# A change to a kernel

A Trainium2 kernel in raw Bass. Each change is traced through the code before it is run; then its result is given, and at the end why.

## The inputs

From the reference program:

~~~python
D_MODEL = 1024
BATCH = 1
SEQ = 256
DEPTH = 2
GLA_HEADS = 4
GLA_VW = D_MODEL // 2
GLA_DV = GLA_VW // GLA_HEADS
GLA_KW = GLA_VW // 2
GLA_DK = GLA_KW // GLA_HEADS
GLA_LORA = 16
GLA_TAU = 16.0
GLA_CHUNK = 64
RWKV_W = D_MODEL - GLA_VW
RWKV_HEAD = 64
RWKV_HEADS = RWKV_W // RWKV_HEAD
RWKV_W_LORA = 32
RWKV_A_LORA = 32
RWKV_G_LORA = 96
RWKV_LNX_EPS = 64e-5
ATT_HEADS = 8
ATT_HEAD = D_MODEL // ATT_HEADS
IDX_HEADS = 8
IDX_DIM = 64
TOPK_MAX = 256
Q_BLOCK = 128
ROPE_THETA = 10000.0
NEG = -1e30
PEER_HEADS = 8
PEER_DKEY = 128
PEER_NKEYS = 128
PEER_N_EXPERTS = PEER_NKEYS * PEER_NKEYS
PEER_TOPK = 16
PEER_TOKEN_BLOCK = 128
DN_ALPHA = (2 * DEPTH) ** 0.25
DN_BETA = (8 * DEPTH) ** -0.25
LN_EPS = 1e-5
N_EVEN = (DEPTH + 1) // 2
N_ODD = DEPTH // 2
GLA_SPLITS = (GLA_KW, GLA_KW, GLA_VW, GLA_VW, GLA_LORA)
RWKV_SPLITS = (RWKV_W, RWKV_W, RWKV_W, RWKV_W_LORA, RWKV_A_LORA, RWKV_G_LORA)
GLA_IN = sum(GLA_SPLITS)
RWKV_IN = sum(RWKV_SPLITS)
F32 = jnp.float32
def setup_inputs(seed=0):
    out = dict(first_inputs(seed))
    for name, value in second_inputs(seed + 1).items():
        if name != "x":
            out[name + "_2"] = value
    return out
def setup_inputs(seed=0):
    import zlib
    import numpy as np
    out = dict(_drawn_inputs(seed))
    spreads = {}
    factors = {'gla_a_b': 3.246,
     'rwkv_w2': 8.0,
     'rwkv_lnx_b': 2.705,
     'norm_mix_g_2': 3.392,
     'conv_b_2': 11.827,
     'conv_ln_g_2': 18.013,
     'conv_ln_b_2': 16.28,
     'hgrn_onorm_g_2': 8.0,
     'norm_xa_g_2': 8.0,
     'norm_mem_g_2': 7.655,
     'router_group_b_2': 64.0,
     'router_expert_b_2': 43.904,
     'final_norm_g_2': 7.858,
     'norm_ffn_g_2': 8.0,
     'router_group_w_2': 3.857,
     'router_expert_w_2': 3.713,
     'moe_w_gate_2': 3.492,
     'moe_w_up_2': 3.306,
     'moe_w_down_2': 3.3}
    for name, (base, spread) in spreads.items():
        noise = np.random.default_rng([zlib.crc32(name.encode()), seed]).standard_normal(out[name].shape)
        drawn = base * np.exp(spread * noise) if base else spread * noise
        out[name] = jnp.asarray(drawn.astype(out[name].dtype))
    for name, factor in factors.items():
        out[name] = (out[name] * factor).astype(out[name].dtype)
    return out
~~~

## The kernel

This version passes the check below. Parts that the changes do not touch are left out, as marked.

~~~python
from contextlib import ExitStack
import numpy as np
import concourse.bass as bass
from concourse import mybir
ALU = mybir.AluOpType
ACT = mybir.ActivationFunctionType
AXX = mybir.AxisListType.X
F32 = mybir.dt.float32
U32 = mybir.dt.uint32
I32 = mybir.dt.int32
F32R = mybir.dt.float32r
P = 128
T = 256
# ... lines 14 to 26 left out
NKEYS = 128
# ... lines 28 to 32 left out
JC = 2
TG = 32
JG = 8
PEER_SLOTS = NKEYS // JC
# ... lines 37 to 111 left out
def two_blocks(nc, x, mem, consts, cols, rows, small, subk, wfix, peer, moe, gtab, ctab, kvtab, out):
    ring_at = -(-nc.sbuf_base // 32) * 32
    ring = nc.alloc_sbuf_tensor("ring", [P, NSLOT, SLOT], F32)
# ... lines 115 to 131 left out
    htab = nc.dram_tensor("hidden_table", (P, NKEYS * T), F32).ap()
# ... lines 133 to 176 left out
    def S(name):
        if name not in sems:
            sems[name] = nc.alloc_semaphore(name)
        return sems[name]
# ... lines 181 to 887 left out
    g_out = [A(4096 * n, NKEYS, TG) for n in range(2)]
    ohI = [A(10240 + 1024 * n, 8, P) for n in range(2)]
    ohJ = [A(12288 + 1024 * n, 8, P) for n in range(2)]
    h_out = [ring[:, 1, 2048 * n:2048 * n + 2048].rearrange("p (j t) -> p j t", j=JG) for n in range(2)]
    g_in = [A(2048 * n, T // TG, JG, TG) for n in range(2)]
    h_in = [A(4096 + 2048 * n, JG, T) for n in range(2)]
# ... lines 894 to 951 left out
    GROUPS = T // 8
    SHARE = TG // 8
    BLOCK = JG // JC
# ... lines 955 to 957 left out
    def groups_at(l, c):
        first, many = GATES_FROM[l], GATES_TO - GATES_FROM[l]
        return [g for g in range(GROUPS) if first + g * many // GROUPS == c]
    half_full = [S(f"half{h}_loaded") for h in range(2 * NSLOT)]
    g_stored = [S(f"g_stored{q}") for q in range(2)]
    h_stored = [S(f"h_stored{q}") for q in range(2)]
# ... lines 964 to 980 left out
    def peer_tensor(pe, l):
# ... lines 982 to 1005 left out
        hb, gb = PEER_SLOTS * l, GROUPS * l
        def experts_h(c):
            if c >= 2:
                pe.wait_ge(S("h_gelu"), hb + c - 1)
            for j in range(JC):
                m = JC * (hb + c) + j
                pe.wait_ge(S("w1_lo"), m + 1)
                for k in range(KD):
                    last = three_passes(pe, ps[:, c % 2, j * T:(j + 1) * T],
                                        (u_hi[m % NB][:, k, :], u_lo[m % NB][:, k, :]),
                                        (xT_hi[:, k, :], xT_lo[:, k, :]), k == 0, k == KD - 1)
                last.then_inc(S("h_mm"), 1)
        def turn_slots():
            pe.wait_ge(S("slots_ready"), 2 * l + 1)
            for n, src in enumerate((slotI, slotJ, slotG)):
                for tt in range(TT):
                    o = (2 * (n % 2) + tt) * P
                    last = pe.transpose(ps[:, 6 + n // 2, o:o + P], src[:, tt, :], ident)
            last.then_inc(S("slots_mm"), 1)
        def gates(g):
            pe.wait_ge(S("g_onehot"), gb + g + 1)
            pe.wait_ge(S("g_gated"), gb + g + 1)
            if g >= 2:
                pe.wait_ge(S("g_ev"), gb + g - 1)
            u = g % 2
            for t in range(8):
                last = pe.matmul(ps[:, 2 + 2 * u + t // 4, t % 4 * P:(t % 4 + 1) * P], ohI[u][:, t, :],
                                 ohJ[u][:, t, :], start=True, stop=True)
            last.then_inc(S("g_mm"), 1)
        def experts_y(c):
            pe.wait_ge(S("coef"), hb + c + 1)
            for j in range(JC):
                m = JC * (hb + c) + j
                pe.wait_ge(S("w2_lo"), m + 1)
                for tt in range(TT):
                    q = slice(tt * P, (tt + 1) * P)
                    for h in range(2):
                        d = slice(512 * h, 512 * h + 512)
                        last = three_passes(pe, bank(4 + 2 * tt + h), (coef_hi[c % 2][:, j, q], coef_lo[c % 2][:, j, q]),
                                            (v_hi[m % NB][:, d], v_lo[m % NB][:, d]),
                                            c == 0 and j == 0, c == PEER_SLOTS - 1 and j == JC - 1)
                last.then_inc(S("y_mm"), 1)
        pe.wait_ge(S("psc_ev"), 8 * l + 8)
        pe.wait_ge(S("x_split"), l + 1)
        for c in range(PEER_SLOTS):
            experts_h(c)
            if c == SLOTS_AT[l]:
                turn_slots()
            for g in groups_at(l, c):
                gates(g)
        pe.wait_ge(S("g_ev"), gb + GROUPS)
        for c in range(PEER_SLOTS):
            experts_y(c)
    def peer_scalar(act, l):
        hb, gb = PEER_SLOTS * l, GROUPS * l
        def round_x():
            act.wait_ge(S("rows_taken"), ROWS_T[f"xtp{l}"] + 4)
            act.copy(xT_hi, xT[:, :, :]).then_inc(S("x_hi"), 1)
        if l == 0:
            round_x()
        for g in range(4):
            act.wait_ge(S("pq_mm"), 4 * l + g + 1)
            act.copy(qTp[:, 2 * g:2 * g + 2, :], bank(4 + g, 2, T)).then_inc(S("pq_ev"), 1)
        if l == 1:
            std_on_scalar(act, "nm", rsm_m)
        for b in range(8):
            tt, c, h4 = b // 4, b // 2 % 2, b % 2
            act.wait_ge(S("psc_mm"), 8 * l + b + 1)
            act.copy(s_sb[:, tt, 8 * c + 4 * h4:8 * c + 4 * h4 + 4, :], bank(b, 4, P)).then_inc(S("psc_ev"), 1)
        if l == 1:
            memory_scalar(act)
            round_x()
        def split_u(c, j):
            m = JC * (hb + c) + j
            if j == 0:
                act.wait_ge(*u_loaded(l, c))
            if c >= 2:
                act.wait_ge(S("h_mm"), m - NB + 1)
            act.copy(u_hi[m % NB], u_raw(c, j)).then_inc(S("w1_hi"), 1)
        def gelu(c):
            q = c // BLOCK
            act.wait_ge(S("h_mm"), JC * (hb + c + 1))
            if c % BLOCK == 0 and q >= 2:
# ... lines 1089 to 1098 stand in the diff
            if g % SHARE == 0 and c >= 2:
                act.wait_ge(g_stored[c % 2], 16 * (4 * l + c // 2))
# ... lines 1101 to 1109 stand in the diff
                act.wait_ge(*v_loaded(l, c))
            if c == 1:
                act.wait_ge(S("h_mm"), JC * (hb + PEER_SLOTS))
            if c >= 2:
                act.wait_ge(S("y_mm"), m - NB + 1)
            act.copy(v_hi[m % NB], v_raw(c, j)).then_inc(S("w2_hi"), 1)
        def round_coef(c):
            act.wait_ge(S("coef_full"), hb + c + 1)
            if c == 1:
                act.wait_ge(S("h_mm"), JC * (hb + PEER_SLOTS))
            if c >= 2:
                act.wait_ge(S("y_mm"), JC * (hb + c - 1))
            at = c % BLOCK * JC
            act.copy(coef_hi[c % 2], h_in[c // BLOCK % 2][:, at:at + JC, :]).then_inc(S("coef_hi"), 1)
        for c in range(2):
            for j in range(JC):
                split_u(c, j)
        for c in range(PEER_SLOTS):
            if c + 2 < PEER_SLOTS:
                split_u(c + 2, 0)
            if c == PEER_SLOTS - 1:
                split_v(0, 0)
                round_coef(0)
                split_v(0, 1)
            gelu(c)
            if c + 2 < PEER_SLOTS:
                split_u(c + 2, 1)
            if c == EXP_AT[l]:
                act.wait_ge(S("gate_in"), l + 1)
                act.activation(bv, bv, ACT.Exp).then_inc(S("gate_exp"), 1)
            for g in groups_at(l, c):
                take_gates(g)
        for c in range(1, PEER_SLOTS):
            split_v(c, 0)
            round_coef(c)
            split_v(c, 1)
        std_on_scalar(act, f"lnf{l}", lnst2[:, :, 14:15])
    def peer_vector(dve, l):
        hb, gb = PEER_SLOTS * l, GROUPS * l
        take_transposed(dve, xT, f"xtp{l}")
        done, spent, paced = 0, 0, False
        def split_x():
            dve.wait_ge(S("x_hi"), l + 1)
            if l == 1:
                dve.wait_ge(S("kv_stored"), 32)
            dve.tensor_tensor(xT_lo, xT[:, :, :], xT_hi.bitcast(F32), ALU.subtract).then_inc(S("x_split"), 1)
        def residue_u():
            nonlocal done
            for j in range(JC):
                m = JC * (hb + done) + j
                dve.wait_ge(S("w1_hi"), m + 1)
                dve.tensor_tensor(u_lo[m % NB], u_raw(done, j), u_hi[m % NB].bitcast(F32), ALU.subtract)\
                   .then_inc(S("w1_lo"), 1)
            done += 1
        def between(work):
            nonlocal spent
            spent += work
            if paced and spent >= 24:
                residue_u()
                spent = 0
        def top16(src, vals, idx, n, work):
            for r in range(2):
                q = slice(8 * r, 8 * r + 8)
                for i in range(n):
                    last = dve.max(vals[:, i, q], src(i))
                    between(work)
                link(last)
                for i in range(n):
                    last = dve.max_index(idx[:, i, q], vals[:, i, q], src(i))
                    between(work)
                if r == 0:
                    link(last)
                    for i in range(n):
                        last = dve.match_replace(src(i), vals[:, i, q], src(i), TAKEN)
                        between(work)
                link(last)
        if l == 1:
            memory_vector(dve)
        else:
            split_x()
# ... lines 1190 to 1235 left out
        dve.wait_ge(S("slots_mm"), l + 1)
        dve.tensor_copy(arena[:, 16384:16896], bank(6))
        dve.tensor_copy(GT, ps[:, 7, 0:T]).then_inc(S("slots_ready"), 1)
        dve.wait_ge(S("slots_ready"), 2 * l + 2)
        def one_hots(g):
            u, t8 = g % 2, slice(8 * g, 8 * g + 8)
            if g >= 2:
                dve.wait_ge(S("g_mm"), gb + g - 1)
            dve.tensor_tensor(ohJ[u], over(K("iota"), 1, 8), along(JT[:, t8], P), ALU.is_equal).then_inc(S("g_j"), 1)
            dve.tensor_tensor(ohI[u], over(K("iota"), 1, 8), along(IT[:, t8], P), ALU.is_equal).then_inc(S("g_onehot"), 1)
        for c in range(PEER_SLOTS):
            for g in groups_at(l, c):
                while done < min(c + 2, PEER_SLOTS):
                    residue_u()
                one_hots(g)
        while done < PEER_SLOTS:
            residue_u()
        def product(c):
            b = c // BLOCK
            if c % BLOCK == 0:
                dve.wait_ge(block_in[b % 2], 32 * (8 * l + b // 2 + 1))
            at = c % BLOCK * JC
            h_ = h_in[b % 2][:, at:at + JC, :].rearrange("p j (c t) -> p j c t", t=TG)
            dve.tensor_tensor(h_, h_, g_in[b % 2][:, :, at:at + JC, :].rearrange("p c j t -> p j c t"), ALU.mult)\
               .then_inc(S("coef_full"), 1)
        def residue_v(c, j):
            m = JC * (hb + c) + j
            dve.wait_ge(S("w2_hi"), m + 1)
            dve.tensor_tensor(v_lo[m % NB], v_raw(c, j), v_hi[m % NB].bitcast(F32), ALU.subtract).then_inc(S("w2_lo"), 1)
        def residue_coef(c):
            at = c % BLOCK * JC
            dve.wait_ge(S("coef_hi"), hb + c + 1)
            dve.tensor_tensor(coef_lo[c % 2], h_in[c // BLOCK % 2][:, at:at + JC, :], coef_hi[c % 2].bitcast(F32),
                              ALU.subtract).then_inc(S("coef"), 1)
        for c in range(PEER_SLOTS):
            product(c)
            residue_v(c, 0)
            residue_coef(c)
            residue_v(c, 1)
        dve.wait_ge(S("y_mm"), JC * PEER_SLOTS * (l + 1))
        for tt in range(TT):
            for h in range(2):
                xs = xtok[:, tt, 512 * h:512 * h + 512]
                last = dve.scalar_tensor_tensor(xs, xs, ALPHA, bank(4 + 2 * tt + h), ALU.mult, ALU.add)
        link(last)
        layer_norm_rows(dve, f"lnf{l}", TT, lambda i: xtok[:, i, :], D, LN_EPS, lnst2)
        dve.wait_ge(S("lnrow_in"), 32 * l + 32)
        link(dve.tensor_tensor(xtok[:, :, :], xtok[:, :, :], over(lnrow[:, 0, :], 1, TT), ALU.mult))
        link(dve.tensor_tensor(xtok[:, :, :], xtok[:, :, :], over(lnrow[:, 1, :], 1, TT), ALU.add))
        dve.sem_inc(S("x_ready"), 1)
    def load_peer(sp, l):
        hb, gb = PEER_SLOTS * l, GROUPS * l
        def load_u(c):
            if c >= 4:
                sp.wait_ge(S("w1_lo"), JC * (hb + c - 3))
            elif c % 2 == 0:
                last = before_peer[l]
                name, count = used[at_seq[last - (last - (3, 0)[c // 2]) % NSLOT]]
                sp.wait_ge(S(name), count)
            sp.dma_start(half_slot(c % 4), peer[hb + c, :, 0:2048]).then_inc(half_full[c % 4], 16)
        def load_v(c):
            if c >= 8:
                sp.wait_ge(S("w2_lo"), JC * (hb + c - 7))
            elif c < 4:
                sp.wait_ge(S("w1_lo"), JC * (hb + PEER_SLOTS - 4 + c + 1))
            elif c < 6:
                for q in range(2):
                    sp.wait_ge(h_stored[q], 16 * (8 * l + 8))
            else:
                sp.wait_ge(S("h_mm"), JC * (hb + PEER_SLOTS))
            sp.dma_start(half_slot(c % 8), peer[hb + c, :, 2048:4096]).then_inc(half_full[c % 8], 16)
        def load_block(b):
            q = b % 2
            if b >= 2:
                sp.wait_ge(S("coef"), hb + BLOCK * (b - 1))
            else:
                for n in range(2):
                    sp.wait_ge(g_stored[n], 16 * (4 * l + 4))
            sp.wait_ge(h_stored[q], 16 * (8 * l + b // 2 + 1))
            sp.dma_start(g_in[q].rearrange("p c j t -> p c (j t)"),
# ... lines 1316 to 1327 stand in the diff
            if c + 8 < PEER_SLOTS:
                load_v(c + 8)
            if c % BLOCK == BLOCK - 1 and c // BLOCK + 2 < PEER_SLOTS // BLOCK:
                load_block(c // BLOCK + 2)
    def select_pool(pool, l):
        tv5 = tv.rearrange("p (a c h) k -> p a c h k", a=TT, c=2)
        tif5 = tif.rearrange("p (a c h) k -> p a c h k", a=TT, c=2)
        for tt in range(TT):
            pool.wait_ge(S("keys_best"), TT * l + tt + 1)
            for h in range(8):
                last = pool.tensor_tensor(cand[:, tt, h, :].rearrange("p (a b) -> p a b", a=TOPK),
                                          along(tv5[:, tt, 0, h, :], TOPK), over(tv5[:, tt, 1, h, :], 1, TOPK), ALU.add)
            last.then_inc(S("sums"), 1)
        for n in range(4):
            pool.wait_ge(S("key_marked"), 4 * l + n + 1)
            o4 = oneh[n % 2].rearrange("p (h k) a -> p h k a", h=8)
            pool.tensor_tensor(o4, o4, over(tif5[:, n // 2, n % 2], 2, TOPK), ALU.mult).then_inc(S("key_picked"), 1)
    def gate_one_hots(pool, l):
        gb = GROUPS * l
        pool.wait_ge(S("slots_ready"), 2 * l + 2)
        for g in range(GROUPS):
            u = g % 2
            pool.wait_ge(S("g_j"), gb + g + 1)
            pool.tensor_tensor(ohJ[u], ohJ[u], along(GT[:, 8 * g:8 * g + 8], P), ALU.mult).then_inc(S("g_gated"), 1)
    q_raw, qi_raw, kv_raw = A(0, TT, D), A(2048, TT, 512), A(3072, TT, 328)
    q_rot, rotA, rotB = A(3776, TT, D), A(5824, D), A(6848, D)
    qT, qi_rot, qiT = A(7872, 8, T), A(9920, TT, 512), A(10944, 4, T)
    k_rot, kT, ki_rot, kiT = A(11968, TT, P), A(12224, T), A(12480, TT, P), A(12736, T)
    wis = A(12992, TT, 8)
    relu_s = A(13008, TT * 8, T)
    score, selm, negm = A(17104, TT, T), A(17616, TT, T), A(18128, TT, T)
    logit, pT = A(18640, 8, T), A(20688, 2, 8 * P)
    m8, hmax, hsum = A(22736, TT, 8), A(22752, 8), A(22760, 8)
    oT = A(0, 8, T)
    lnst3 = A(22800, TT, 16)
    def odd_tensor(pe):
        pe.wait_ge(S("x_ready"), 2)
        pe_transpose_tokens(pe, xtok, "xto")
        pe.wait_ge(S("rows_taken"), ROWS_T["xto"] + 4)
        for n, (name, w) in enumerate((("oqi", 512), ("okv", 328), ("oq0", 512), ("oq1", 512))):
            chunk_wait(pe, SEQ[name])
            for tt in range(TT):
                last = pe_tokens(pe, slot(name, w), 0, w, xT, tt, 2 * ((n + 2) % 4) + tt)
            last.then_inc(S("odd_tensor"), 1)
        pe.wait_ge(S("odd_vector"), ODD_DVE["oi_rot"])
        for tt in range(TT):
            for i in range(4):
                o = (2 * (i % 2) + tt) * P
                last = pe.transpose(ps[:, 4 + i // 2, o:o + P], qi_rot[:, tt, i * P:(i + 1) * P], ident)
        for n, src in enumerate((k_rot, ki_rot)):
            for tt in range(TT):
                o = (2 * n + tt) * P
                last = pe.transpose(ps[:, 6, o:o + P], src[:, tt, :], ident)
        last.then_inc(S("odd_tensor"), 1)
        pe.wait_ge(S("odd_vector"), ODD_DVE["oi_ev"])
        pe.wait_ge(S("odd_scalar"), ODD_ACT["oin_ev"] + 3)
        for tt in range(TT):
            for p in range(2):
                q = slice(64 * p, 64 * p + 64)
                for i in range(4):
                    last = pe.matmul(ps[:, 4 * tt + 2 * p + i // 2, (i % 2) * T:(i % 2 + 1) * T],
                                     qiT[q, i, tt * P:(tt + 1) * P], kiT[q, :], start=True, stop=True)
            last.then_inc(S("odd_tensor"), 1)
        pe.wait_ge(S("odd_scalar"), ODD_ACT["os_ev"] + 1)
        pe.wait_ge(S("odd_vector"), ODD_DVE["oq_rot"])
        pe_transpose_tokens(pe, q_rot, "oqt")
        pe.wait_ge(S("rows_taken"), ROWS_T["oqt"] + 4)
        for tt in range(TT):
            for h in range(8):
                last = pe.matmul(ps[:, 4 * tt + h // 2, (h % 2) * T:(h % 2 + 1) * T], qT[:, h, tt * P:(tt + 1) * P], kT,
                                 start=True, stop=True)
            last.then_inc(S("odd_tensor"), 1)
        for tt in range(TT):
            pe.wait_ge(S("odd_vector"), ODD_DVE["op"] + 4 * tt)
            for st in range(tt + 1):
                for h in range(8):
                    last = pe.transpose(ps[:, 2 * st + h // 4, (h % 4) * P:(h % 4 + 1) * P],
                                        logit[:, h, st * P:(st + 1) * P], ident)
            last.then_inc(S("odd_tensor"), 1)
            pe.wait_ge(S("odd_vector"), ODD_DVE["opt_ev"] + 4 * tt)
# ... lines 1408 to 1554 left out
    def mix2_tensor(pe):
# ... lines 1556 to 1633 left out
        pe.wait_ge(S("h_out"), 1)
# ... lines 1635 to 1638 left out
        pe.wait_ge(S("h_out"), 2)
# ... lines 1640 to 1704 left out
    def mix2_vector(dve):
# ... lines 1706 to 1807 left out
        dve.tensor_tensor(o_h, o_h, gsil, ALU.mult).then_inc(S("h_out"), 1)
# ... lines 1809 to 1811 left out
        last.then_inc(S("h_out"), 1)
# ... lines 1813 to 1935 left out
    cnt, upto, before, over_, nth = (A(R_AT + 456 + 32 * n, 32) for n in range(5))
# ... lines 1937 to 2277 left out
    def load_moe(sp):
        base = SEQ["moe"]
        def load(n, of):
            s = (base + n) % NSLOT
            sp.dma_start(ring[:, s, :], of).then_inc(full[s], 16)
# ... lines 2283 to 2288 left out
        for n, (kind, b) in enumerate(CHUNKS):
            if n < NSLOT:
                name, count = used[at_seq[base + n - NSLOT]]
                sp.wait_ge(S(name), count)
            else:
                sp.wait_ge(S("mo_lo"), UNIT_NO[CHUNKS[n - NSLOT] + (3,)] + 1)
            if b == NEXP and not spare:
                sp.wait_ge(S("tables"), 1)
                spare += [sp.value_load(eq_i[0:1, q:q + 1], min_val=0, max_val=NEXP - 1) for q in range(3)]
# ... lines 2298 to 2301 left out
    def store(sp):
        sp.wait_ge(S("out_ready"), 1)
        sp.dma_start(out.rearrange("(a p) d -> p a d", p=P), fo).then_inc(S("stored"), 16)
        sp.wait_ge(S("stored"), 16)
    def load_fixed(sp, first, last):
        for n in range(first, last):
            peer_done = [l for l in range(2) if 0 <= n - after_peer[l] < NSLOT]
            for l in peer_done:
                sp.wait_ge(S("w2_lo"), JC * (PEER_SLOTS * l + PEER_SLOTS - 6 + 2 * (n - after_peer[l])))
            if n >= NSLOT and not peer_done:
                name, count = used[at_seq[n - NSLOT]]
                sp.wait_ge(S(name), count)
            name = at_seq[n]
            s = SMALL_CHUNK.get(name, SLOT)
            sp.dma_start(ring[:, n % NSLOT, 0:s], wfix[FIX.index(name), :, 0:s]).then_inc(full[n % NSLOT], 16)
    with block_ctx as block:
        @block.sync
        def _(sp):
            load_fixed(sp, 0, after_peer[0])
            load_peer(sp, 0)
            load_fixed(sp, after_peer[0], after_peer[1])
            load_peer(sp, 1)
            load_fixed(sp, after_peer[1], SEQ["moe"])
            load_moe(sp)
            store(sp)
# ... lines 2327 to 2372 left out
def kernel(**inputs):
# ... lines 2374 to 2424 left out
    peer = np.empty((2, PEER_SLOTS, P, SLOT), np.float32)
    u = g["peer_u"].reshape(2, NKEYS, PEER_SLOTS, JC, KD, P)
    peer[..., :SLOT // 2] = u.transpose(0, 2, 5, 3, 4, 1).reshape(2, PEER_SLOTS, P, SLOT // 2)
    v = g["peer_v"].reshape(2, NKEYS, PEER_SLOTS, JC, D)
    peer[..., SLOT // 2:] = v.transpose(0, 2, 1, 3, 4).reshape(2, PEER_SLOTS, P, SLOT // 2)
# ... lines 2430 to 2435 left out
    arrays = {"x": g["x"][0], "mem": g["mem_2"][0], "consts": shape_constants(),
              "cols": np.ascontiguousarray(colpack), "rows": np.ascontiguousarray(rowpack),
              "small": small, "subk": np.ascontiguousarray(subk), "wfix": wfix,
              "peer": peer.reshape(2 * PEER_SLOTS, P, SLOT), "moe": moe.reshape(NEXP * 3, P, SLOT)}
    nc = _bacc.Bacc("TRN2", target_bir_lowering=False, num_devices=1)
    aps = {n: nc.dram_tensor(f"in_{n}_dram", a.shape, F32, kind="ExternalInput").ap() for n, a in arrays.items()}
    gtab = nc.dram_tensor("gate_table", (T // TG, P, NKEYS * TG), F32).ap()
# ... lines 2443 to 2445 left out
    two_blocks(nc, out=out, gtab=gtab, ctab=ctab, kvtab=kvtab, **aps)
    r = _run(nc, [{f"in_{n}_dram": a for n, a in arrays.items()}], core_ids=[0])
    return r.results[0]["out_0_dram"].reshape(1, T, D)
~~~

## The check

Each version is built for the chip and then run in the instruction-level simulator with its race detector on. The run must end, and the outputs must be finite and agree with the reference within bounds. A version can fail by a data race, a semaphore race, a deadlock, NaN or inf, wrong values, a read of memory that it has not written, or a refusal by the build. The simulator fills memory that was never written with NaN and refuses most reads of bytes that still belong to an earlier tile.

## Change 1, to the kernel above

~~~diff
--- before.py
+++ after.py
@@ -1089,10 +1089,6 @@
                 act.wait_ge(h_stored[q % 2], 16 * (8 * l + q // 2))
             at = c % BLOCK * JC
             act.activation(h_out[q % 2][:, at:at + JC, :], bank(c % 2, JC, T), ACT.Gelu).then_inc(S("h_gelu"), 1)
-            if c % BLOCK == BLOCK - 1:
-                act.wait_ge(S("h_gelu"), hb + c + 1)
-                act.dma_start(htab[:, JG * T * q:JG * T * (q + 1)], h_out[q % 2].rearrange("p j t -> p (j t)"))\
-                   .then_inc(h_stored[q % 2], 16)
         def take_gates(g):
             c = g // SHARE
             act.wait_ge(S("g_mm"), gb + g + 1)
@@ -1101,9 +1097,6 @@
             u, at = g % 2, g % SHARE * 8
             act.copy(g_out[c % 2][:, :, at:at + 8].rearrange("p j t -> p t j"),
                      ps[:, 2 + 2 * u:4 + 2 * u, :].rearrange("p b (t j) -> p (b t) j", t=4)).then_inc(S("g_ev"), 1)
-            if g % SHARE == SHARE - 1:
-                act.wait_ge(S("g_ev"), gb + g + 1)
-                act.dma_start(gtab[c], g_out[c % 2].rearrange("p j t -> p (j t)")).then_inc(g_stored[c % 2], 16)
         def split_v(c, j):
             m = JC * (hb + c) + j
             if j == 0:
@@ -1316,12 +1309,30 @@
                          gtab[:, :, JG * TG * b:JG * TG * (b + 1)].rearrange("c p x -> p c x")).then_inc(block_in[q], 16)
             sp.dma_start(h_in[q].rearrange("p j t -> p (j t)"), htab[:, JG * T * b:JG * T * (b + 1)])\
               .then_inc(block_in[q], 16)
+        def store_h(q):
+            sp.wait_ge(S("h_gelu"), hb + BLOCK * (q + 1))
+            sp.dma_start(htab[:, JG * T * q:JG * T * (q + 1)], h_out[q % 2].rearrange("p j t -> p (j t)"))\
+              .then_inc(h_stored[q % 2], 16)
+        def store_gates(c):
+            sp.wait_ge(S("g_ev"), gb + SHARE * (c + 1))
+            sp.dma_start(gtab[c], g_out[c % 2].rearrange("p j t -> p (j t)")).then_inc(g_stored[c % 2], 16)
+        def store_of(c):
+            if c % BLOCK == BLOCK - 1:
+                store_h(c // BLOCK)
+            for g in groups_at(l, c):
+                if g % SHARE == SHARE - 1:
+                    store_gates(g // SHARE)
         for c in range(PEER_SLOTS):
             load_u(c)
+            if c >= 6:
+                store_of(c - 6)
         load_v(0)
         load_v(1)
+        for c in range(PEER_SLOTS - 6, PEER_SLOTS - 1):
+            store_of(c)
         load_block(0)
         load_block(1)
+        store_of(PEER_SLOTS - 1)
         for c in range(2, 8):
             load_v(c)
         for c in range(PEER_SLOTS):
~~~

### Trace

1. The diff, hunk by hunk.
- Hunk 1 removes from `gelu` ACT's wait on `h_gelu` and its DMA from `h_out[q % 2]` to `htab`, with `h_stored[q % 2]` +16.
- Hunk 2 removes from `take_gates` ACT's wait on `g_ev` and its DMA from `g_out[c % 2]` to `gtab[c]`, with `g_stored[c % 2]` +16.
- Hunk 3 adds `store_h`, `store_gates` and `store_of` to `load_peer` on SP. They run six slots behind `load_u`, then for slots 58 to 62 after `load_v(1)`, then for slot 63 after `load_block(1)`.

2. Numbers. `PEER_SLOTS` = 64, `JC` = 2, `BLOCK` = 4 (16 h blocks), `GROUPS` = 32, `SHARE` = 4 (8 gate chunks). Each `h_stored` gets 8 increments of 16 per layer and each `g_stored` gets 4. These match `16 * (8 * l + 8)` and `16 * (4 * l + 4)`.

3. Is each store still behind its data? `store_h(q)` waits `h_gelu >= hb + 4(q+1)`, and `gelu` increments once per slot. At q=0 it waits for 4, at q=7 for 32 and at q=15 for 64, counted from hb. The removed wait `hb + c + 1` with c = 4q+3 has the same value. `store_gates(c)` waits `gb + 4(c+1)`, and the removed one was `gb + g + 1` with g = 4c+3, again equal. The increments sit on the producing ACT instructions, and the Trainium skill's PSUM page says engine-attached updates fire on completion. The DMA therefore reads finished bytes.

4. Did the removed waits protect anything else? Both stood directly before their DMA. The next ACT write to the same half of `h_out` waits `h_stored[q % 2] >= 16*(8l + q//2)`, and to the same `g_out` it waits `g_stored[c % 2] >= 16*(4l + c//2)`. For q=2 that is 16 (block 0 stored) and for q=15 it is 7*16 (block 13 stored). Both lines remain, so the overwrite hazard is closed by completion semaphores.

5. Can two in-flight stores blur one semaphore? The Trainium skill's DMA page warns that a partial count can be filled by another DMA on the same semaphore. Block 14 goes out after `h_gelu` reaches 60, hence after `gelu(56)`, which waited for block 12's full count. Gate chunk c is likewise behind `take_gates(4c)`, which waited for chunk c-2. Across layers, `load_v(4)` on SP waits for all h stores and `load_block(0)` for all gate stores before layer 1 begins on SP. One store per semaphore is in flight at a time.

6. Can SP stall in the main loop on a store that needs a later load? First store: iteration 9 runs `load_u(9)`, then `store_h(0)` needing `gelu(3)`. Before `gelu(3)`, ACT runs `split_u(5, 0)`, and load 5 is already issued. In general, slot c-6 on ACT needs loads only through c-4, while SP has issued through c. The gates of slot c-6 on PE and DVE need residues through slot c-5. That direction has two slots to spare.

7. Can ACT wait on a store that SP cannot reach? `gelu(4q)`, q ≥ 2, waits for block q-2, whose last slot is 4q-5, so its store follows `load_u(4q+1)`. That load needs `w1_lo >= 2*(hb+4q-2)`, i.e. residues through slot 4q-3. ACT, standing at slot 4q, has split beyond that, and its prior wait on `h_mm` for slot 4q implies residues through 4q. For q=2: `load_u(9)` needs residues through 5 and `gelu(8)` implies 8. For q=15: the store of block 13 (slot 55) is at iteration 61, before any tail. No cycle.

8. The same for gates. `take_gates(4c)` waits for chunk c-2, whose last group is five earlier. If that group sits at slot s' and 4c at slot s, the store follows `load_u(s'+6)`, needing residues through s'+2. Before 4c, DVE ran `while done < min(c + 2, PEER_SLOTS)`, so residues reach s+1, which covers it when s ≥ s'+1. The values of `GATES_FROM` and `GATES_TO` are left out. Only five groups apart falling into one slot would break this, and 32 groups spread at about one per slot do not do that. The DVE and PE waits for slot selection and `EXP_AT` do not depend on stores beyond those ACT has already passed.

9. The tail. `load_v(1)` waits `w1_lo >= 2*(hb+62)`, residues through slot 61. ACT splits 61 at its slot 59. Its waits before then concern blocks up to 12 at `gelu(56)`, stored in iteration 57, and `gelu(60)` needs block 13 from iteration 61. The gate wait with the latest target is `take_gates(28)` on chunk 5, group 23, which a spread over the slots puts in the main loop. SP reaches slots 58 to 62 next: `store_h(14)` needs `gelu(59)`, which asks for nothing unissued.

10. Is the late `store_of(63)` a deadlock, given that `load_block(0)` wants every gate store? At ACT slot 63, `round_coef(0)` precedes `gelu(63)` and waits for `coef_full`, which waits for `block_in`, which needs `load_block(0)`. So the h block 15 store must come after `load_block(0)`, as placed. This order also proves that no group lies at slot 63: `take_gates` there would follow `round_coef(0)`, and the version before the change would have hung. All gate stores are therefore within `store_of(0..62)`. `load_block(0)` and `load_block(1)` need only h blocks 0 and 1, and the `coef` wait applies only from b=2.

11. After that, `store_h(15)` waits `h_gelu >= hb+64`. `gelu(63)` needs `split_v(0,0)` (load 0 issued), `round_coef(0)` (block 0 issued) and `h_mm` of slot 63. Then `load_v(4)` waits `h_stored[1]` at 16*(8l+8), whose last store is now issued. `load_v(2)` and `load_v(3)` are delayed by this store, but ACT asks for `split_v(2)` only after `gelu(63)`.

12. Overwrites by loads: `g_in` and `h_in` lie in arena words 0 to 8191, the same as both `g_out`. `load_block` waits on both `g_stored` at the full count before writing. The V load into the `h_out` ring slot waits for all h stores. DRAM reads of `htab` block b wait `h_stored[q] >= 16*(8l+b//2+1)`, and layer 1 rewrites come after DVE consumed every `block_in`.

13. Legality: SP may issue plain DMAs between SBUF and DRAM, and the access patterns are unchanged. `hb`, `gb`, `l`, `groups_at` and `half_slot` are in scope, and no memory is added.

14. Forecast: the riskiest new ordering is `store_of(63)` behind `load_block`, closed by `round_coef(0)` preceding `gelu(63)`. The left-out gate schedule is the residue of doubt, and a hang would be the failure there. The version should pass.

Verdict before the run: it passes the check (chance of passing: 90 in 100).

### Result

The version passed the check. It also gave the right result on a Trainium2 chip.

## Why change 1 passed

A near version deadlocked:

~~~text
DeadlockException: Deadlock detected!
simulate(): machine quiescent with 20 timeline(s) still parked — deadlock:
  core 0 I-10616: parked on SemWait { wait: SyncWait { sync_type: semaphore, id: 125, ant_name: Some("coef"), wait_mode: sem_ge_imm, wait_value: Some(1), wait_reg: None }, receive_overhead_ns: 12 }
  core 0 I-1276: parked on SemWait { wait: SyncWait { sync_type: semaphore, id: 143, ant_name: Some("x_ready"), wait_mode: sem_ge_imm, wait_value: Some(2), wait_reg: None }, receive_overhead_ns: 8 }
[cut]
~~~

From that version to this one:

~~~diff
--- before.py
+++ after.py
@@ -1329,8 +1329,9 @@
         load_v(0)
         load_v(1)
-        for c in range(PEER_SLOTS - 6, PEER_SLOTS):
+        for c in range(PEER_SLOTS - 6, PEER_SLOTS - 1):
             store_of(c)
         load_block(0)
         load_block(1)
+        store_of(PEER_SLOTS - 1)
         for c in range(2, 8):
             load_v(c)
~~~

The place that could most easily break is the last h store. On ACT, the last trip of `for c in range(PEER_SLOTS):` runs `round_coef(0)` before `gelu(63)`. `round_coef(0)` waits for `coef_full`. `product(0)` raises that semaphore only after `block_in`, which `load_block(0)` on SP feeds. `store_h(15)` waits for `h_gelu >= hb + 64`, which is `gelu(63)`. SP must therefore issue `load_block(0)` before it waits for that store. The line `store_of(PEER_SLOTS - 1)` after `load_block(1)` does this, and `range(PEER_SLOTS - 6, PEER_SLOTS - 1)` keeps slot 63 out of the earlier loop.

The near version ran slot 63 in that loop. SP then waited for `gelu(63)`, ACT for `coef_full`, DVE for `block_in`, and nobody issued the load. The message fits: a wait on `coef` for 1 is likely `experts_y(0)` of layer 0, since no `coef` was ever produced. The wait on `x_ready` for 2 is downstream, and the other parked timelines are cut.

Before the change ACT issued this store itself, after `gelu(63)`, so SP's queue never held it in front of `load_block(0)`. The deciding rule comes from the code: an engine's stream does not pass a wait that is not met, so a cycle through SP, ACT and DVE stands still.

The trace in hindsight. The forecast was right. Step 10 decided it: `round_coef(0)` precedes `gelu(63)`, so the last store must follow `load_block(0)`. The near run confirms that cycle.

Step 6 is false in "two slots to spare": slot c-6 on ACT needs loads through c-4 and SP has issued through c, which leaves four.

Step 8 rests on the left-out `GATES_FROM` and `GATES_TO`; "about one per slot" is a guess, and so is the gate part of step 9. The pass shows that this schedule does not hang. Step 12 places the V load in the `h_out` slot without the left-out `half_slot`.

To carry over. When stores move from a compute engine's queue to the queue that also issues loads, check for each moved wait whether its producer needs a load that stands later on that same queue, the last trip above all.
